# A change to a kernel

A Trainium2 kernel in raw Bass. Each change is traced through the code before it is run; then its result is given, and at the end why.

## The inputs

From the reference program:

~~~python
D_MODEL = 1024
BATCH = 1
SEQ = 512
DEPTH = 1
DEC_BATCH = 8
DEC_SEQ = 4
PAST_LEN = 2048
PAGE_SIZE = 128
HEAD_DIM = 64
POOL_WINDOWS = (2, 4, 8, 16)
POOL_GROUP = D_MODEL // 16
POOL_WIDTH = POOL_GROUP * len(POOL_WINDOWS)
POOL_BUF = max(POOL_WINDOWS) - 1
NSA_HEADS = D_MODEL // 128
NSA_KV_HEADS = 2
NSA_HPG = NSA_HEADS // NSA_KV_HEADS
NSA_WIDTH = NSA_HEADS * HEAD_DIM
KV_WIDTH = 2 * NSA_KV_HEADS * HEAD_DIM
CMP_BLOCK = 32
CMP_STRIDE = 16
SLC_BLOCK = 64
SLC_TOPK = 16
WINDOW = 512
SEL_Q_BLOCK = 32
WIN_Q_BLOCK = 128
MEM_TOKENS = 256
MEM_HEADS = 4
MEM_WIDTH = MEM_HEADS * HEAD_DIM
NUM_BUCKETS = 32
MAX_DISTANCE = 128
N_EXPERTS = 32
TOP_K = 4
D_FF = D_MODEL
SWIGLU_ALPHA = 1.702
SWIGLU_LIMIT = 7.0
MOE_BLOCK = 64
N_BRANCH = 3
EPS = 1e-6
IN_SPLITS = (POOL_WIDTH, NSA_WIDTH, MEM_WIDTH, KV_WIDTH, KV_WIDTH, KV_WIDTH, 3 * NSA_HEADS, N_BRANCH * D_MODEL)
D_IN = sum(IN_SPLITS)
SCALE = HEAD_DIM ** -0.5
kernel_name = "hybrid_pool_nsa_memxattn_moe_step"
~~~

The reference program's inputs, by name, type and shape:

~~~text
x_prompt: float32 [1, 512, 1024]
x_sample: float32 [8, 4, 1024]
cache_cmp_kv: float32 [1, 160, 128, 2, 2, 64]
cache_slc_kv: float32 [1, 160, 128, 2, 2, 64]
cache_win_kv: float32 [1, 8, 512, 2, 2, 64]
cache_mem_kv: float32 [1, 8, 256, 2, 4, 64]
state_pool: float32 [1, 8, 15, 256]
page_table: int32 [8, 16]
mem_prompt: float32 [1, 256, 1024]
rel_bias: float32 [32, 8]
norm1_g: float32 [1, 1024]
w_in: float32 [1, 1024, 4888]
nsa_qk_norm: float32 [1, 4, 64]
mem_qk_norm: float32 [1, 2, 64]
cmp_w: float32 [1, 2, 32, 64, 64]
cmp_pe: float32 [1, 2, 32, 64]
pool_w: float32 [1, 4, 64, 64]
pool_scale: float32 [1, 256]
mem_norm_g: float32 [1, 1024]
w_mem_kv: float32 [1, 1024, 512]
w_up_pool: float32 [1, 256, 1024]
w_up_nsa: float32 [1, 512, 1024]
w_up_mem: float32 [1, 256, 1024]
w_out: float32 [1, 1024, 1024]
norm2_g: float32 [1, 1024]
router_w: float32 [1, 1024, 32]
router_b: float32 [1, 32]
w_gu: float32 [1, 32, 1024, 2048]
b_gu: float32 [1, 32, 2048]
w_down: float32 [1, 32, 1024, 1024]
b_down: float32 [1, 32, 1024]
~~~

## The kernel

This version passes the check below. Parts that the changes do not touch are left out, as marked.

~~~python
import math
from contextlib import ExitStack
import numpy as np
import concourse.bass as bass
from concourse import mybir
F32 = mybir.dt.float32
BF16 = mybir.dt.bfloat16
I32 = mybir.dt.int32
U32 = mybir.dt.uint32
ALU = mybir.AluOpType
ACT = mybir.ActivationFunctionType
AX = mybir.AxisListType.X
# ... lines 13 to 17 left out
NT = 5
ROWS = [128, 128, 128, 128, 32]
KD = D // 128
# ... lines 21 to 36 left out
WTOK = 1560
# ... lines 38 to 55 left out
def shape_constants():
# ... lines 57 to 72 left out
    c["c_before"] = np.triu(np.ones((128, 128), np.float32), 1)
# ... lines 74 to 126 left out
def lay_out(a):
# ... lines 128 to 138 left out
    f["w_tok"] = np.concatenate([q, w[:, qm0:c0], w[:, s0:s0 + 128], w[:, w0:w0 + 128], w[:, c0:s0],
# ... lines 140 to 191 left out
def build_program(nc, i, o, stop_after=99):
    ctx = ExitStack()
    with ctx:
        of_phase = []
        def sem(name):
            of_phase.append(nc.alloc_semaphore(name=name))
            return of_phase[-1]
# ... lines 199 to 207 left out
        psum = ctx.enter_context(nc.psum_tensor("psum", [128, 8, 512], F32))
# ... lines 209 to 222 left out
        def bank(b, n=1):
            return psum[:, b] if n == 1 else psum[:, b:b + n]
        ident = take(128)
        ones = take(128)
# ... lines 227 to 231 left out
        sumsq, root, rinv = take(8), take(8), take(8)
# ... lines 233 to 238 left out
        hT = take(KD, NTOK)
        gates = take(NT, 24)
        oT_at = cursor[0]
        oT_nsa = take(4, NTOK)
        oT_mem = take(2, NTOK)
        oT_pool = take(2, NTOK)
        tail_base = cursor[0]
        qT = take(4, NTOK)
        qmT = take(2, NTOK)
        ksT = take(NTOK)
        kwT = take(NTOK)
        kmT = take(2, MEM)
        v_slc = take(NT, 128)
        v_win = take(NT, 128)
        zm = take(2, 512)
        kcT = take(NS + 1, 128)
        v_cmp = take(NS + 1, 128)
        phase_base = cursor[0]
        mT = take(KD, MEM)
        w_tok = take(KD, WTOK)
        w_mem = take(KD, 512)
        w_u_at = cursor[0]
        w_u = take(KD, 256)
        mem = take(2, D)
        xT = take(2, D)
        zt = arena[:, oT_at:oT_at + 2 * WTOK].rearrange("p (b n) -> p b n", b=2)
        zsq = take(D)
        gain_rows = take(1408)
        ss16, rt16, ri16 = take(16), take(16), take(16)
# ... lines 268 to 274 stand in the diff
        table = [arena[:, a:a + BIASL] for a in at_words]
        scr_desc = scratch("scr_desc", [8, 128 * BIASL])
        cursor[0] = phase_base
        page_row = take(NS * PAGES, dt=U32)
        after_pages = cursor[0]
        u_prompt = take(2, 16 + NP_TOK)
        u_sample = take(2, NS, 16 + TS)
        sum_a = take(2, 16 + NP_TOK)
        sum_b = take(2, 16 + NP_TOK)
        ssum_a = take(2, NS, 16 + TS)
        ssum_b = take(2, NS, 16 + TS)
        dT = take(2, NTOK)
        inv_count = take(2, NP_TOK)
        w_pool = take(2, 128)
        hist = take(256)
        u_rows = take(2, 256)
        u_new = take(2, NS * TS)
        early_base = cursor[0]
        gain_kc = take(128)
        w_cmp = take(2, 8, 128)
        pe_cmp = take(2, 8, 2)
        sub_rows = take(2, ROWF)
        early_end = cursor[0]
        assert early_end <= w_u_at
        s_cw = lasting("s_cw")
        s_pg = sem("s_pg")
        s_ix = sem("s_ix")
        page_list = sub_rows[:, 1, 0:NS * PAGES].bitcast(I32)
        s_sub = [lasting(f"s_sub{n}") for n in range(3)]
        s_subw = [lasting(f"s_subw{n}") for n in range(3)]
        s_const = sem("s_const")
        s_gain = sem("s_gain")
        s_rel, s_rp = sem("s_rel"), sem("s_rp")
# ... lines 308 to 313 stand in the diff
        s_pool = sem("s_pool")
        s_root = sem("s_root")
        s_gc = sem("s_gc")
        s_xT = [sem(f"s_xT{n}") for n in range(7)]
        s_xn = sem("s_xn")
        s_fix = sem("s_fix")
        s_tp = sem("s_tp")
        s_hT = sem("s_hT")
        s_zp = sem("s_zp")
        s_ze = sem("s_ze")
        s_sq = sem("s_sq")
        s_ss = sem("s_ss")
        s_rt = sem("s_rt")
        s_zn = sem("s_zn")
        s_vc = sem("s_vc")
        s_gn = sem("s_gn")
        s_zo = [sem(f"s_zo{n}") for n in range(2)]
        s_mo = sem("s_mo")
        s_tq = sem("s_tq")
        s_te = sem("s_te")
        s_cp = sem("s_cp")
        s_up = sem("s_up")
        s_ue = sem("s_ue")
        s_pl = sem("s_pl")
        s_uz = sem("s_uz")
        s_ht = sem("s_ht")
        s_he = sem("s_he")
        s_uo = sem("s_uo")
        s_dT = sem("s_dT")
# ... lines 343 to 354 left out
        rows_of = lambda n: ROWS[n] if n < NT else 128
        src = lambda n: x[0:rows_of(n), n, :] if n < NT else mem[:, n - NT, :]
        dstT = lambda n: hT[:, :, 128 * n:128 * n + rows_of(n)] if n < NT else mT[:, :, 128 * (n - NT):128 * (n - NT) + 128]
# ... lines 358 to 374 left out
        def bf16_parts(link, pool, parts, rest, part_f32):
            for part in range(3):
                q = slice(32 * part, 32 * part + 32)
# ... lines 378 to 386 left out
        SP_PAGES, ACT_PAGES, POOL_PAGES = range(0, 7), range(7, 10), range(10, PAGES)
        def load_page(eng, dst, table, s, pg, sem):
            at = PAGES * s + pg
            first = eng.value_load(page_row[0:1, at:at + 1], min_val=0, max_val=n_rows - 128)
            eng.dma_start(dst, i[table][bass.ds(first, 128)]).then_inc(sem, 16)
        def gather_page(pool, dst, table, s, pg, sem):
            at = PAGES * s + pg
            pool.indirect_dma_start(dst, None, i[table], bass.IndirectOffsetOnAxis(page_row[:, at:at + 1], 0)).then_inc(sem, 16)
        def load_sub(eng, s, pgs):
            for pg in pgs:
                load_page(eng, page_of(sub_buf(s), pg), "cache_cmp", s, pg, s_sub[s % 3])
        def gather_sub(pool, s):
            for pg in POOL_PAGES:
                gather_page(pool, page_of(sub_buf(s), pg), "cache_cmp", s, pg, s_subw[s % 3])
        with nc.Block() as block:
            @block.sync
            def _(sp):
                def load_x(n):
                    r = rows_of(n)
                    from_ = i["x_all"][128 * n:128 * n + r] if n < NT else i["mem"][128 * (n - NT):128 * (n - NT) + 128]
                    sp.dma_start(src(n), from_).then_inc(s_x[n], 16)
                def load_turned(n):
                    r = rows_of(n)
                    if n >= 2:
                        sp.wait_ge(s_hT, n - 1)
                    sp.dma_start(xT[:, n % 2, 0:KD * r], i["x_turned"][n, :, 0:KD * r]).then_inc(s_xT[n], 16)
                w = i["w_tok"].rearrange("(k p) n -> p k n", p=128)
                def load_w_tok(c):
                    a, b = CH[c]
# ... lines 416 to 422 stand in the diff
                load_x(1)
                load_turned(1)
                load_w_tok(1)
                for part in range(3):
                    sp.dma_start(rel_rest[32 * part:32 * part + 32], i["rel_bias"]).then_inc(s_rel, 16)
                for c in range(2, 4):
                    load_w_tok(c)
                sp.dma_start(gain_rows, i["gain_rows"].partition_broadcast(128).rearrange("p a n -> p (a n)")
                             ).then_inc(s_gain, 16)
                for n in range(2, 7):
                    load_x(n)
                for n in range(2, 4):
                    load_turned(n)
                sp.dma_start(w_mem, i["w_mem"].rearrange("(k p) n -> p k n", p=128)).then_inc(s_wmem, 16)
                sp.dma_start(w_u, i["w_u"].rearrange("(k p) n -> p k n", p=128)).then_inc(s_wmem, 16)
                sp.dma_start(desc_b[0:97].bitcast(I32), i["c_dist_desc"]).then_inc(s_oh, 16)
                sp.dma_start(asc_b[0:97].bitcast(I32), i["c_dist_asc"]).then_inc(s_oh, 16)
                sp.dma_start(out_ws[:, 0:508], i["cache_win"][:, 4:512]).then_inc(s_cp, 16)
                sp.dma_start(out_ps[:, 0:11], i["state_pool"][:, 4:15]).then_inc(s_cp, 16)
                load_turned(4)
                for n in range(NT):
                    r = ROWS[n]
                    z = zt[0:r, n % 2]
                    sp.wait_ge(s_zn, n + 1)
                    sp.wait_ge(s_ze, 4 * n + 4)
                    if n < 4:
                        oc, os_, ow = tok_rows(out_cp, n), tok_rows(out_sp, n), tok_rows(out_wp, n)
                        sp.dma_start(ow[:, 0:128], z[:, 896:1024]).then_inc(s_zo[n % 2], 16)
                        sp.dma_start(ow[:, 128:256], z[:, 1408:1536]).then_inc(s_zo[n % 2], 16)
# ... lines 452 to 462 left out
                sp.dma_start(out_mp.rearrange("(m p) c -> p m c", p=128), zm).then_inc(s_mo, 16)
                sp.wait_ge(s_zp, 22)
                sp.dma_start(page_list, i["page_list"].partition_broadcast(128).rearrange("p a n -> p (a n)")).then_inc(s_pg, 16)
                sp.dma_start(inv_count, i["c_inv_count"].rearrange("p (k t) -> p k t", k=2)).then_inc(s_pl, 16)
                sp.dma_start(w_pool, i["w_pool"].rearrange("k p n -> p k n")).then_inc(s_pl, 16)
                sp.dma_start(hist[0:120], i["state_pool"].rearrange("s t c -> (s t) c")).then_inc(s_pl, 16)
                sp.dma_start(w_cmp, i["w_cmp"].rearrange("p (c j m) -> p c j m", c=2, j=8)).then_inc(s_cw, 16)
                sp.dma_start(pe_cmp, i["pe_cmp"].rearrange("p (c j r) -> p c j r", c=2, j=8)).then_inc(s_cw, 16)
                sp.dma_start(gain_kc, i["gain_rows"][:, 1280:1408].partition_broadcast(128)
                             .rearrange("p a n -> p (a n)")).then_inc(s_cw, 16)
                sp.wait_ge(s_ix, 1)
                load_sub(sp, 0, range(0, 10))
                for h in range(NH):
                    if h in BY_DVE:
                        sp.wait_ge(s_td, BY_DVE.index(h) + 1)
                    else:
                        sp.wait_ge(s_ta, by_act(h))
                    sp.dma_start(scr_desc[h].rearrange("(p m) -> p m", p=128), table[h]).then_inc(s_tw, 16)
                    load_sub(sp, 1, range(h + h // 3, h + 1 + (h + 1) // 3) if h < 7 else range(9, 10))
                sp.wait_ge(s_he, 4)
                sp.dma_start(out_pp, u_rows[0:15, 0]).then_inc(s_uo, 16)
                sp.dma_start(out_ps[:, 11:15], u_rows[0:32, 1]).then_inc(s_uo, 16)
                sp.wait_ge(s_zo[0], 16 * 15)
                sp.wait_ge(s_zo[1], 16 * 10)
                sp.wait_ge(s_mo, 16)
                sp.wait_ge(s_cp, 32)
                sp.wait_ge(s_uo, 32)
                sp.wait_ge(s_tw, 16 * NH)
            @block.scalar
# ... lines 492 to 498 stand in the diff
                    act.activation(root[0:r, n:n + 1], sumsq[0:r, n:n + 1], ACT.Sqrt, bias=eps[0:r],
                                   scale=1.0 / D).then_inc(s_root, 1)
                def evacuate(n):
                    r = ROWS[n]
                    if n >= 2:
                        act.wait_ge(s_zo[n % 2], 80 * (n // 2))
                        act.wait_ge(s_tq, 2 * n - 2)
                        act.wait_ge(s_vc, n - 1)
                    if n == NT - 1:
                        act.wait_ge(s_zp, 4 * n + 3)
                        for j in range(4):
                            ins = act.activation(zt[0:r, n % 2, 384 * j:384 * j + 384], bank(2)[32 * j:32 * j + 32, 0:384], ACT.Copy)
                            if j:
                                ins.then_inc(s_ze, 1)
                    for c, (a, b) in enumerate(CH):
                        if n == NT - 1 and c < 3:
                            continue
                        act.wait_ge(s_zp, 4 * n + c + 1)
                        if n == 0:
                            act.wait_ge(s_xn, 1)
                            act.activation(zt[0:r, 0, a:b], bank(2 + c)[0:r, 0:b - a], ACT.Copy, scale=rinv[0:r, 0:1]).then_inc(s_ze, 1)
                        else:
                            act.activation(zt[0:r, n % 2, a:b], bank(2 + c)[0:r, 0:b - a], ACT.Copy).then_inc(s_ze, 1)
                def evacuate_mem(m):
                    act.wait_ge(s_zp, 21 + m)
                    act.activation(zm[:, m], bank(2 + m), ACT.Copy).then_inc(s_ze, 1)
                def roots(n):
                    r = rows_of(n)
                    act.wait_ge(s_ss, n + 1)
                    act.activation(rt16[0:r], ss16[0:r], ACT.Sqrt, bias=eps[0:r], scale=1.0 / HD).then_inc(s_rt, 1)
                def heads_out(n):
                    r = ROWS[n]
                    t = slice(128 * n, 128 * n + r)
                    act.wait_ge(s_tq, 2 * n + 1)
                    act.activation(qT[:, :, t], bank(6)[:, 0:4 * r].rearrange("p (a b) -> p a b", a=4), ACT.Copy,
                                   scale=QSCALE).then_inc(s_te, 1)
                    act.wait_ge(s_tq, 2 * n + 2)
                    b7 = bank(7)[:, 0:4 * r].rearrange("p (a b) -> p a b", a=4)
                    act.activation(qmT[:, :, t], b7[:, 0:2], ACT.Copy, scale=QSCALE).then_inc(s_te, 1)
                    act.activation(ksT[:, t], b7[:, 2], ACT.Copy).then_inc(s_te, 1)
                    act.activation(kwT[:, t], b7[:, 3], ACT.Copy).then_inc(s_te, 1)
                def keys_out(m):
# ... lines 541 to 548 stand in the diff
                    if n >= 2:
                        heads_out(n - 2)
                for m in range(2):
                    evacuate_mem(m)
                    roots(NT + m)
                    heads_out(NT - 2 + m)
                for m in range(2):
                    keys_out(m)
                def table_out(h):
                    act.wait_ge(s_tb, h + 1)
                    act.activation(table[h], table_psum(h), ACT.Copy).then_inc(s_ta, 1)
                act.wait_ge(s_uz, 1)
                for k in range(2):
                    act.wait_ge(s_up, 2 * k + 1)
                    act.activation(u_prompt[:, k, 16:16 + HALF], bank(2 + 2 * k)[:, 0:HALF], ACT.Copy).then_inc(s_ue, 1)
                    if k == 0:
                        act.wait_ge(s_bc, 1)
                        act.activation(bias_cmp_p.rearrange("p h m -> p m h"),
                                       bank(0)[:, 0:8 * SHIFTS].rearrange("p (m h) -> p m h", h=8), ACT.Copy).then_inc(s_bce, 1)
                    act.wait_ge(s_up, 2 * k + 2)
                    b = bank(3 + 2 * k)
                    act.activation(u_prompt[:, k, 16 + HALF:], b[:, 0:NP_TOK - HALF], ACT.Copy).then_inc(s_ue, 1)
                    act.activation(u_sample[:, k, :, 16:], b[:, NP_TOK - HALF:HALF].rearrange("p (s t) -> p s t", t=TS),
                                   ACT.Copy).then_inc(s_ue, 1)
                    act.activation(u_new[:, k], b[:, NP_TOK - HALF:HALF], ACT.Copy).then_inc(s_ue, 1)
                    for h in (1, 3, 4) if k == 0 else (5, 6, 7):
                        table_out(h)
                for k in range(2):
                    act.wait_ge(s_ht, k + 1)
                    act.activation(u_sample[:, k, :, 1:16], bank(6 + k)[:, 0:120].rearrange("p (s t) -> p s t", t=15),
                                   ACT.Copy).then_inc(s_he, 1)
                act.wait_ge(s_ht, 3)
                act.activation(u_rows[0:15, 0], bank(0)[0:15, 0:256], ACT.Copy).then_inc(s_he, 1)
                act.wait_ge(s_ht, 4)
                act.activation(u_rows[0:32, 1], bank(1)[0:32, 0:256], ACT.Copy).then_inc(s_he, 1)
                for h in range(2):
                    for k in range(2):
                        act.wait_ge(s_pp, 2 * h + k + 1)
                        act.activation(oT_pool[:, k, h * HALF:(h + 1) * HALF], bank(2 + 2 * k + h)[:, 0:HALF], ACT.Copy,
                                       scale=psc[:, k:k + 1]).then_inc(s_po, 1)
            @block.vector
            def _(dve):
                link = linked(dve, s_dve, [0])
                dve.memset(ones, 1.0).then_inc(s_ones, 1)
                dve.memset(eps, EPS).then_inc(s_ones, 1)
                dve.memset(rel_parts[96:97], NEG).then_inc(s_r97, 1)
                def norm(n):
# ... lines 596 to 606 stand in the diff
                    dve.tensor_tensor(dstT(n), xT[:, n % 2].rearrange("p (k t) -> p k t", k=KD),
                                      g1c.unsqueeze(2).to_broadcast([128, KD, 128]), ALU.mult).then_inc(s_hT, 1)
# ... lines 609 to 626 stand in the diff
                    heads = 16 if n < NT else 4
                    z = zt[0:r, n % 2, 0:D] if n < NT else zm[:, n - NT, 0:256]
                    g = gain_rows[0:r, 0:D] if n < NT else gain_rows[0:r, D:D + 256]
                    zh = z.rearrange("p (h d) -> p h d", d=HD)
                    dve.wait_ge(s_sq, n + 1)
                    dve.tensor_reduce(ss16[0:r, 0:heads], zsq[0:r, 0:heads * HD].rearrange("p (h d) -> p h d", d=HD),
                                      AX, ALU.add).then_inc(s_ss, 1)
                    dve.wait_ge(s_rt, n + 1)
                    link(dve.reciprocal(ri16[0:r, 0:heads], rt16[0:r, 0:heads]))
# ... lines 636 to 654 stand in the diff
                dve.wait_ge(s_zp, 22)
                dve.memset(u_prompt[:, :, 0:16], 0.0).then_inc(s_uz, 1)
                dve.wait_ge(s_rp, 12)
                dve.wait_ge(s_r97, 1)
                dve.tensor_copy(rel97[0:97], rel_parts[0:97].unsqueeze(2).to_broadcast([97, 8, 128])).then_inc(s_r97, 1)
                dve.wait_ge(s_pg, 16)
                dve.tensor_scalar(page_row, page_list, float(PAGE), cols[:, 0:1], ALU.mult, ALU.add).then_inc(s_ix, 1)
                for h in BY_DVE:
                    dve.wait_ge(s_tb, h + 1)
                    dve.tensor_copy(table[h], table_psum(h)).then_inc(s_td, 1)
                dve.wait_ge(s_pl, 48)
                dve.wait_ge(s_uz, 1)
                us, sa, sb_ = u_sample, ssum_a, ssum_b
                W = 16 + NP_TOK
                WS = 16 + TS
                for k in range(2):
                    u, a, b = u_prompt[:, k], sum_a[:, k], sum_b[:, k]
                    dve.wait_ge(s_ue, 4 * k + 4)
                    link(dve.tensor_tensor(a[:, 1:W], u[:, 1:W], u[:, 0:W - 1], ALU.add))
                    link(dve.tensor_tensor(b[:, 3:W], a[:, 3:W], a[:, 1:W - 2], ALU.add))
                    if k:
                        link(dve.tensor_tensor(a[:, 7:W], b[:, 7:W], b[:, 3:W - 4], ALU.add))
                        link(dve.tensor_tensor(b[:, 15:W], a[:, 15:W], a[:, 7:W - 8], ALU.add))
                    link(dve.tensor_copy(a[64:128, 16:W], b[64:128, 16:W]))
                    link(dve.tensor_tensor(a[:, 16:W], a[:, 16:W], inv_count[:, k], ALU.mult))
                    dve.tensor_tensor(dT[:, k, 0:NP_TOK], a[:, 16:W], u[:, 16:W], ALU.subtract).then_inc(s_dT, 1)
                dve.wait_ge(s_he, 2)
                for k in range(2):
                    x_, y_, z_ = us[:, k], sa[:, k], sb_[:, k]
# ... lines 684 to 691 left out
                    for h in range(2):
                        q = slice(64 * h, 64 * h + 64)
                        link(dve.tensor_scalar(z_[q, :, 16:WS], y_[q, :, 16:WS], 1.0 / (2, 4, 8, 16)[2 * k + h], None, ALU.mult))
                    dve.tensor_tensor(dT[:, k, NP_TOK:].rearrange("p (s t) -> p s t", t=TS), z_[:, :, 16:WS],
                                      x_[:, :, 16:WS], ALU.subtract).then_inc(s_dT, 1)
            @block.gpsimd
            def _(pool):
                pool.wait_ge(s_rel, 48)
                bf16_parts(linked(pool, s_rp, [0]), pool, rel_parts, rel_rest, rel_part)
                for n in range(NT + 2):
                    r = rows_of(n)
                    if n:
                        pool.wait_ge(s_ss, n)
                    if n == 0:
                        pool.wait_ge(s_root, 7)
                    if n < NT:
                        pool.wait_ge(s_ze, 4 * n + 2)
                        z = zt[0:r, n % 2, 0:D]
                        pool.tensor_tensor(zsq[0:r], z, z, ALU.mult).then_inc(s_sq, 1)
                        pool.wait_ge(s_ze, 4 * n + 3)
                        pool.tensor_copy(v_slc[0:r, n], zt[0:r, n % 2, 1280:1408])
                        pool.tensor_copy(v_win[0:r, n], zt[0:r, n % 2, 1408:1536]).then_inc(s_vc, 1)
                    else:
                        pool.wait_ge(s_ze, 16 + n)
                        z = zm[:, n - NT, 0:256]
                        pool.tensor_tensor(zsq[:, 0:256], z, z, ALU.mult).then_inc(s_sq, 1)
                pool.wait_ge(s_zp, 22)
                pool.wait_ge(s_ix, 1)
                for s in range(2):
                    gather_sub(pool, s)
            @block.tensor
            def _(pe):
# ... lines 724 to 734 stand in the diff
                    if n == NT - 1:
                        pe.wait_ge(s_ze, 4 * n - 3)
                        for k in range(KD):
                            for j in range(4):
# ... lines 739 to 745 stand in the diff
                            mm = pe.matmul(bank(5)[0:r, 0:b - a], dstT(n)[:, k], w_tok[:, k, a:b], start=(k == 0), stop=(k == KD - 1))
                        mm.then_inc(s_zp, 1)
# ... lines 748 to 764 stand in the diff
                        pe.wait_ge(s_ze, 19)
# ... lines 766 to 773 stand in the diff
                        r = ROWS[n]
                        z = zt[0:r, n % 2]
                        if n:
                            pe.wait_ge(s_te, 4 * n - 3)
                        for p in range(4):
                            mm = pe.transpose(bank(6)[:, p * r:(p + 1) * r], z[:, p * 128:p * 128 + 128], ident[0:r, 0:r])
                        mm.then_inc(s_tq, 1)
                        if n:
                            pe.wait_ge(s_te, 4 * n)
                        for p in range(4):
                            mm = pe.transpose(bank(7)[:, p * r:(p + 1) * r], z[:, 512 + p * 128:640 + p * 128],
                                              ident[0:r, 0:r])
                        mm.then_inc(s_tq, 1)
                    else:
                        pe.wait_ge(s_te, 20 + n - NT)
                        for p in range(2):
                            mm = pe.transpose(bank(7)[:, p * 128:(p + 1) * 128], zm[:, n - NT, p * 128:p * 128 + 128], ident)
                        mm.then_inc(s_tq, 1)
                for n in range(1, 7):
                    project(n - 1)
                    if n >= 3:
                        heads(n - 3)
                project(6)
                for n in range(4, 7):
                    heads(n)
                def bias_table(h):
                    if h == 1:
                        pe.wait_ge(s_bce, 1)
                    elif h >= 2 and h - 2 in BY_DVE:
# ... lines 803 to 806 left out
                    pe.matmul(bank(b0), rel97[0:97, h], desc_b[0:97, 0:512], start=True, stop=True)
                    pe.matmul(bank(b1)[:, 0:BIASL - 512], rel97[0:97, h], desc_b[0:97, 512:], start=True, stop=True
# ... lines 809 to 830 left out
                for k in range(2):
                    pe.transpose(bank(6 + k)[:, 0:120], hist[0:120, k * 128:k * 128 + 128], ident[0:120, 0:120]
                                 ).then_inc(s_ht, 1)
                pe.wait_ge(s_ue, 8)
                for k in range(2):
                    mm = pe.transpose(bank(0)[0:15, k * 128:k * 128 + 128], u_prompt[:, k, 16 + NP_TOK - 15:], ident)
                mm.then_inc(s_ht, 1)
                for k in range(2):
                    mm = pe.transpose(bank(1)[0:32, k * 128:k * 128 + 128], u_new[:, k], ident)
# ... lines 840 to 956 left out
        with nc.Block() as block:
# ... lines 958 to 995 left out
            def _(act):
# ... lines 997 to 1002 left out
                for r in range(2):
                    q = slice(64 * r, 64 * r + 64)
# ... lines 1005 to 1021 left out
                def blocks_in(s, c):
# ... lines 1023 to 1027 left out
                    for r in range(2):
                        q = slice(64 * r, 64 * r + 64)
# ... lines 1030 to 1068 left out
            def _(dve):
                link = linked(dve, s_d2, [0])
                dve.tensor_tensor(both_halves, ident[:, 0:64], ident[:, 64:128], ALU.add).then_inc(s_bh, 1)
                dve.wait_ge(s_cw, 48)
                cp = dve.tensor_copy
                def after(s):
# ... lines 1075 to 1082 left out
                    link(dve.tensor_tensor(heads(kn[0:n]), heads(bank(6)[0:n, 0:128]),
                                           kc_ri[0:n].unsqueeze(2).to_broadcast([n, 2, HD]), ALU.mult))
# ... lines 1085 to 1094 left out
            def _(pe):
# ... lines 1096 to 1102 left out
                def tokens(c):
# ... lines 1104 to 1108 left out
                    for q in range(4):
                        if c:
                            pe.wait_ge(s_kv[q], 1)
                        for jj in range(2):
                            for g in range(2):
                                at = 2 * jj + g
                                mm = pe.transpose(bank(q)[:, at * n:(at + 1) * n], rows[:, c, 2 * q + jj, g], ident[0:n, 0:n])
# ... lines 1116 to 1145 left out
                def keys(s):
# ... lines 1147 to 1152 left out
                    pe.transpose(bank(7)[:, 0:n], kn[0:n], ident[0:n, 0:n]).then_inc(s_kt, 1)
# ... lines 1154 to 1181 left out
        C, M, S, W_ = range(4)
# ... lines 1183 to 1211 left out
        with nc.Block() as block:
# ... lines 1213 to 1233 left out
            def _(pool):
                blocks_of = lambda ap: ap.rearrange("p (j k) -> p j k", j=32)
                def mask_blocks(r):
                    pool.wait_ge(d_pk, r + 1)
                    pool.tensor_tensor(blocks_of(scores[:, 0:PAST]), blocks_of(bias_slc),
                                       pick[:, r, 3, 0:32].unsqueeze(2).to_broadcast([128, 32, 64]),
# ... lines 1240 to 1255 left out
            def _(act):
# ... lines 1257 to 1282 left out
                def heads_out(r):
                    filled(act, 6, "o", r)
                    for g in range(2):
                        q = slice(64 * g, 64 * g + 64)
# ... lines 1287 to 1290 left out
                def memory_out(r):
                    b = bank_of("om", r)
                    filled(act, b, "om", r)
                    for mp in range(2):
                        for m2 in range(2):
                            q = slice(64 * m2, 64 * m2 + 64)
# ... lines 1297 to 1317 left out
            def _(dve):
# ... lines 1319 to 1321 left out
                for t in range(TS):
                    q = slice(32 * t, 32 * t + 32)
                    dst = rel_rows[q].rearrange("b (s h t) -> b t s h", s=4, t=TS)[:, t]
                    dve.tensor_copy(dst, rel4[q].unsqueeze(1).to_broadcast([32, 4, 8])).then_inc(s_rr, 1)
                link(dve.memset(q_rows, 0.0))
                link(dve.memset(qm_rows, 0.0))
                for g in range(2):
                    q = slice(64 * g, 64 * g + 64)
# ... lines 1330 to 1332 left out
                for mp in range(2):
                    for m2 in range(2):
                        q = slice(64 * m2, 64 * m2 + 64)
# ... lines 1336 to 1341 left out
                dve.tensor_tensor(bias_new, mask_new, bank(6)[:, 0:32].unsqueeze(1).to_broadcast([128, 2, 32]),
# ... lines 1343 to 1360 left out
                def importance(r):
# ... lines 1362 to 1367 left out
                    dve.tensor_copy(p_exp[0:NCMP_S, r].rearrange("n (s p q) -> n s p q", s=4, p=4),
                                    p_s.unsqueeze(2).to_broadcast([NCMP_S, 4, 4, 8])).then_inc(d_px, 1)
# ... lines 1370 to 1477 left out
            def _(pe):
                rows_of_seq = [slice(32 * s, 32 * s + 32) for s in range(4)]
# ... lines 1480 to 1528 left out
                def turn_compressed(r):
                    pe.wait_ge(d_pn, r + 1)
                    to_fill(pe, 4 + r, "c", r)
                    pe.transpose(bank(4 + r)[0:NCMP_S, 0:128], p_cmp[:, r, 0:NCMP_S], ident).then_inc(full[4 + r], 1)
# ... lines 1533 to 1542 left out
                def turn_memory(r):
# ... lines 1544 to 1546 left out
                    for a in range(2):
                        mm = pe.transpose(bank(6)[:, 128 * a:128 * a + 128], sc_m[:, 128 * a:128 * a + 128], ident)
# ... lines 1549 to 1558 left out
                def turn_selected(r):
                    pe.wait_ge(d_ex, exp_no(S, r))
                    for q in range(4):
                        to_fill(pe, 4 + q, "p", r, q)
                        for a in range(4):
                            at = 128 * (4 * q + a)
                            mm = pe.transpose(bank(4 + q)[:, 128 * a:128 * a + 128], scores[:, at:at + 128], ident)
                        mm.then_inc(full[4 + q], 1)
                    to_fill(pe, 1, "pn", r)
                    pe.transpose(bank(1)[0:32, 0:128], scores[:, PAST:], ident).then_inc(full[1], 1)
# ... lines 1569 to 1582 left out
                def turn_window(r):
                    pe.wait_ge(d_ex, exp_no(W_, r))
                    to_fill(pe, 4, "w", r)
                    for a in range(4):
                        mm = pe.transpose(bank(4)[:, 128 * a:128 * a + 128], sc_w[:, 128 * a:128 * a + 128], ident)
                    mm.then_inc(full[4], 1)
                    to_fill(pe, 0, "wn", r)
                    pe.transpose(bank(0)[0:32, 0:128], new_sc[:, r, 1], ident).then_inc(full[0], 1)
# ... lines 1591 to 1601 left out
                def turn_rows(r):
                    emptied(pe, 2 + r, "sv", r)
                    to_fill(pe, 6, "o", r)
                    pe.transpose(bank(6)[:, 0:128], o_rows[:, r], ident).then_inc(full[6], 1)
                def turn_memory_rows(r):
# ... lines 1607 to 1609 left out
                    for mp in range(2):
                        mm = pe.transpose(bank(b)[:, 128 * mp:128 * mp + 128], om_rows[:, r, 128 * mp:128 * mp + 128], ident)
# ... lines 1612 to 1699 left out
        with nc.Block() as block:
# ... lines 1701 to 1713 left out
            def _(pool):
                for i_q, (n, p) in enumerate(q_steps):
# ... lines 1716 to 1718 left out
                    if kind == MEMB:
                        pool.tensor_tensor(mem_probs(n), mem_probs(n), c[:, 0:4].unsqueeze(2).to_broadcast([128, 4, MEM]),
                                           ALU.mult).then_inc(a_pr, 1)
                    elif kind == CMP:
                        pool.tensor_tensor(compact(n), compact(n), c.rearrange("q (g p) -> q g p", g=2).unsqueeze(3)
                                           .to_broadcast([128, 2, 4, NCMP_P]), ALU.mult).then_inc(a_pr, 1)
# ... lines 1725 to 1777 left out
            def _(dve):
# ... lines 1779 to 1786 left out
                def scores_of(i_q, g):
# ... lines 1788 to 1798 left out
                    elif kind == CMP and g == 0:
# ... lines 1800 to 1810 left out
                        dve.tensor_tensor(sc, sc, best4.unsqueeze(3).to_broadcast([128, 2, 4, NCMP_P]),
# ... lines 1812 to 1851 left out
            def _(pe):
                def queries(i_q):
# ... lines 1854 to 1856 left out
                    tok = slice(128 * t, 128 * t + 128)
# ... lines 1858 to 1862 left out
                    halves = [slice(64 * g, 64 * g + 64) for g in range(2)]
# ... lines 1864 to 1882 left out
                def turn(j):
# ... lines 1884 to 1886 left out
                    for g in range(2):
                        if j:
                            pe.wait_ge((a_ta, a_td)[g], j)
                        for k in range(4):
# ... lines 1891 to 1897 left out
                            mm = pe.transpose(bank(4 + g)[0:rows, 128 * k:128 * k + 128], src, ident)
# ... lines 1899 to 1960 left out
        before = take(128)
# ... lines 1962 to 2038 left out
        with nc.Block() as block:
            @block.sync
            def _(sp):
# ... lines 2042 to 2058 left out
                sp.dma_start(ring[0], weights(slice(0, 1), 0)).then_inc(e_in[0], 16)
                for n in range(NT):
                    if n == NT - 2:
                        sp.wait_ge(x_p, 2 * NT)
                        sp.wait_ge(g_mx, 24)
                        sp.dma_start(ring[1], weights(slice(0, 1), 1)).then_inc(e_in[1], 16)
# ... lines 2065 to 2069 left out
            def _(pool):
# ... lines 2071 to 2078 left out
                link(pool.tensor_tensor(hot_gate.rearrange("p n k e -> p (n k) e"), hot.rearrange("p n k e -> p (n k) e"),
                                        g4.rearrange("p n k -> p (n k)").unsqueeze(2).to_broadcast([128, NT * TOPK, NE]),
# ... lines 2081 to 2106 left out
            def _(dve):
# ... lines 2108 to 2135 left out
                def norm2(n):
                    r = ROWS[n]
                    dve.wait_ge(x_rt, n + 1)
                    link(dve.reciprocal(rinv[0:r, n:n + 1], root[0:r, n:n + 1]))
# ... lines 2140 to 2143 left out
                    dve.scalar_tensor_tensor(x2n[0:r, n % 2], x[0:r, n], rinv[0:r, n:n + 1], g2_row[0:r], ALU.mult, ALU.mult
                                             ).then_inc(x_n, 1)
                def to_hT2(n):
# ... lines 2147 to 2149 left out
                    for h in range(2):
                        dve.wait_ge(x_tp, 2 * n + h + 1)
                        dve.tensor_tensor(hT2[:, n % 2, 4 * h:4 * h + 4, 0:r],
                                          bank(4 + h)[:, 0:4 * r].rearrange("p (a b) -> p a b", a=4),
                                          g2c[:, 4 * h:4 * h + 4].unsqueeze(2).to_broadcast([128, 4, r]), ALU.mult
# ... lines 2155 to 2161 left out
                def logits_in(n):
                    r = ROWS[n]
                    dve.wait_ge(x_lg, n + 1)
                    dve.scalar_tensor_tensor(logit[0:r, n], bank(6)[0:r, 0:NE], rinv[0:r, n:n + 1], router_b[0:r], ALU.mult, ALU.add
# ... lines 2166 to 2193 left out
                dve.tensor_tensor(eg, best[:, :, 0:TOPK], best[:, :, 0:1].to_broadcast([128, NT, TOPK]), ALU.subtract
# ... lines 2195 to 2199 left out
                link(dve.tensor_tensor(flat3(hot), iota32.unsqueeze(1).to_broadcast([128, NT * TOPK, NE]),
                                       flat(best_f).unsqueeze(2).to_broadcast([128, NT * TOPK, NE]), ALU.is_equal))
# ... lines 2202 to 2205 left out
                link(dve.tensor_tensor(g4, eg, eg_sum.unsqueeze(2).to_broadcast([128, NT, TOPK]), ALU.mult))
# ... lines 2207 to 2211 left out
                link(dve.tensor_tensor_scan(ends, ones[:, 0:NE], nblk, 0.0, ALU.mult, ALU.add))
# ... lines 2213 to 2217 left out
                dve.tensor_copy(ebw[0:NBLK + 1], eb[0:NBLK + 1, 0:1].to_broadcast([NBLK + 1, 128])).then_inc(r_eb, 1)
                dve.tensor_copy(n_used[:, 0:1], ends[:, NE - 1:NE])
                dve.wait_ge(r_rank, 1)
                link(dve.tensor_tensor(comb, bank(5)[:, 0:NT * NE].rearrange("p (n e) -> p n e", n=NT),
                                       base_.unsqueeze(1).to_broadcast([128, NT, NE]), ALU.add))
                for n in range(NT):
                    ins = dve.tensor_tensor(hot_any[:, n], hot[:, n], comb[:, n].unsqueeze(1).to_broadcast([128, TOPK, NE]),
# ... lines 2225 to 2237 left out
                for n in range(NT):
# ... lines 2239 to 2241 left out
                    wide = lambda ap, w: ap.unsqueeze(2).to_broadcast([r, TOPK, w])
                    link(dve.tensor_tensor(hot_blk[0:r, s, :, 1], iota128[0:r, 0:NBLK + 1].unsqueeze(1).to_broadcast([r, TOPK, NBLK + 1]),
                                           wide(blk_f[0:r, n], NBLK + 1), ALU.is_equal))
                    dve.tensor_tensor(hot_slot[0:r, s], iota128[0:r, 0:SLOTS].unsqueeze(1).to_broadcast([r, TOPK, SLOTS]),
# ... lines 2246 to 2264 left out
            def _(pe):
                pe.wait_ge(s_hT_again, 16)
                for u in range(24):
# ... lines 2268 to 2271 left out
                    halves = [slice(h * HALF, (h + 1) * HALF) for h in range(2)]
# ... lines 2273 to 2305 left out
                def turn_x(n):
                    r = ROWS[n]
                    for h in range(2):
# ... lines 2309 to 2311 left out
                        for k in range(4):
                            mm = pe.transpose(bank(4 + h)[:, k * r:(k + 1) * r], x[0:r, n, (4 * h + k) * 128:(4 * h + k + 1) * 128],
                                              ident[0:r, 0:r])
# ... lines 2315 to 2350 left out
                pe.matmul(bank(6)[:, 64:65 + NBLK], ebw[0:NBLK + 1], ident[0:NBLK + 1, 0:NBLK + 1], start=True, stop=True
                          ).then_inc(r_ebp, 1)
                pe.wait_ge(r_gm, 3)
                for n in range(NT):
                    r = ROWS[n]
                    out = bank(2)[0:32, 128 * n:128 * n + r] if n < 4 else bank(3)[0:32, 0:r]
                    mm = pe.transpose(out, gmat[0:r, n], ident[0:r, 0:r])
# ... lines 2358 to 2435 left out
        with nc.Block() as block:
            @block.sync
            def _(sp):
                sp.dma_start(ring[2], weights(slice(0, 1), 2)).then_inc(e_in[2], 16)
# ... lines 2440 to 2481 left out
            def _(pool):
                def gather(b):
                    pool.tensor_copy(row_from[:, 0:G].unsqueeze(1), slot_from[:, bass.ds(b, 1)]).then_inc(e_ix, 1)
# ... lines 2485 to 2494 left out
                with pool.Fori(0, NBLK // 9) as nine:
                    with pool.If(9 * nine < blocks):
                        with pool.Fori(0, 9) as one:
                            b = 9 * nine + one
                            with pool.If(b < blocks):
                                pool.wait_ge(e_xT, b + 1)
                                gather(b + 1)
                                pool.tensor_copy(cur_gate[:, 0:G].unsqueeze(1), slot_gate[:, bass.ds(b, 1)]).then_inc(e_ir, 1)
                                pool.tensor_copy(row_to[:, 0:G].unsqueeze(1), slot_row[:, bass.ds(b, 1)]).then_inc(e_ir, 1)
# ... lines 2504 to 2546 left out
            def _(dve):
# ... lines 2548 to 2550 left out
                def to_bias_of(b):
                    dve.tensor_copy(bias_of[0:96], e_match[0:96, bass.ds(b, 1)].to_broadcast([96, 32])).then_inc(e_bs, 1)
# ... lines 2553 to 2601 left out
                for h in range(2):
                    half = slice(512 * h, 512 * h + 512)
                    dve.wait_ge(y_half[h], 16)
                    for k in range(TOPK):
                        ins = dve.tensor_tensor(x_end(ORDER[-1])[:, half], x_end(ORDER[-1])[:, half], four(ORDER[-1])[:, k, half], ALU.add)
# ... lines 2607 to 2697 left out
~~~

## The check

Each version is built for the chip and then run in the instruction-level simulator with its race detector on. The run must end, and the outputs must be finite and agree with the reference within bounds. A version can fail by a data race, a semaphore race, a deadlock, NaN or inf, wrong values, a read of memory that it has not written, or a refusal by the build. The simulator fills memory that was never written with NaN and refuses most reads of bytes that still belong to an earlier tile.

## Change 1, to the kernel above

~~~diff
--- before.py
+++ after.py
@@ -268,7 +268,8 @@
         desc_b = take(BIASL // 2, dt=I32).bitcast(BF16)
         asc_b = take(CMPL // 2, dt=I32).bitcast(BF16)
         rel97 = take(8, 128, dt=BF16)
-        diag = rel97.rearrange("p a b -> p (a b)").bitcast(F32).rearrange("p (s n) -> p s n", s=4)[:, 0:2]
+        diag = rel97.rearrange("p a b -> p (a b)").bitcast(F32).rearrange("p (s n) -> p s n", s=4)
+        root_bank = lambda n: bank(n // 4)[:, 128 * (n % 4):128 * (n % 4) + rows_of(n)]
         assert cursor[0] <= 53000 - 8 * SHIFTS
         mem_at, zsq_at, gain_at = 44454, 48550, 49574
         at_words = [mem_at + BIASL * h for h in range(6)] + [zsq_at + 256, gain_at]
@@ -308,6 +309,7 @@
         s_ones = sem("s_ones")
         s_x = [sem(f"s_x{n}") for n in range(7)]
         s_wtok = [sem(f"s_wtok{c}") for c in range(4)]
+        s_wt0 = sem("s_wt0")
         s_wmem = sem("s_wmem")
         s_act = sem("s_act")
         s_dve = sem("s_dve")
@@ -416,7 +418,9 @@
                     sp.dma_start(w_tok[:, :, a:b], w[:, :, a:b]).then_inc(s_wtok[c], 16)
                 sp.dma_start(gain_cols, i["gain_cols"]).then_inc(s_gc, 16)
                 load_turned(0)
-                load_w_tok(0)
+                for half in range(2):
+                    q = slice(4 * half, 4 * half + 4)
+                    sp.dma_start(w_tok[:, q, 0:512], w[:, q, 0:512]).then_inc(s_wtok[0] if half else s_wt0, 16)
                 load_x(0)
                 for dst, name in ((ident, "c_ident"), (cols[:, 0:5], "c_cols"), (iota32, "c_iota32")):
                     sp.dma_start(dst, i[name]).then_inc(s_const, 16)
@@ -492,7 +496,7 @@
             def _(act):
                 link = linked(act, s_act, [0])
                 act.wait_ge(s_ones, 2)
-                for n in range(7):
+                def mean_square(n):
                     r = rows_of(n)
                     act.wait_ge(s_x[n], 16)
                     link(act.activation(zsq[0:r], src(n), ACT.Square, accum_out=sumsq[0:r, n:n + 1]))
@@ -541,8 +545,13 @@
                     act.wait_ge(s_tq, 11 + m)
                     act.activation(kmT[:, :, 128 * m:128 * m + 128],
                                    bank(7)[:, 0:256].rearrange("p (a b) -> p a b", a=2), ACT.Copy).then_inc(s_te, 1)
+                for n in range(4):
+                    mean_square(n)
                 for n in range(NT):
                     evacuate(n)
+                    if n == 0:
+                        for m in range(4, 7):
+                            mean_square(m)
                     roots(n)
                     act.wait_ge(s_ze, 4 * n + 4)
                     act.activation(gates[0:ROWS[n], n], zt[0:ROWS[n], n % 2, 1536:WTOK], ACT.Sigmoid).then_inc(s_gn, 1)
@@ -596,11 +605,11 @@
                     r = rows_of(n)
                     dve.wait_ge(s_root, n + 1)
                     link(dve.reciprocal(rinv[0:r, n:n + 1], root[0:r, n:n + 1]))
-                    if n >= 2:
-                        dve.wait_ge(s_tp, n - 1)
+                    if n >= 4:
+                        dve.wait_ge(s_tp, n - 3)
                     if n == 0:
                         dve.wait_ge(s_const, 48)
-                    dve.tensor_scalar(diag[0:r, n % 2, 0:r], ident[0:r, 0:r], rinv[0:r, n:n + 1], None, ALU.mult).then_inc(s_xn, 1)
+                    dve.tensor_scalar(diag[0:r, n % 4, 0:r], ident[0:r, 0:r], rinv[0:r, n:n + 1], None, ALU.mult).then_inc(s_xn, 1)
                 def gained(n):
                     dve.wait_ge(s_xT[n], 16)
                     dve.wait_ge(s_gc, 16)
@@ -609,18 +618,16 @@
                 def rooted(n):
                     dve.wait_ge(s_zp, 4)
                     dve.wait_ge(s_tp, n + 1)
-                    dve.tensor_tensor(dstT(n), dstT(n), bank(n % 2)[:, 0:128].unsqueeze(1).to_broadcast([128, KD, 128]),
+                    dve.tensor_tensor(dstT(n), dstT(n), root_bank(n).unsqueeze(1).to_broadcast([128, KD, 128]),
                                       ALU.mult).then_inc(s_fix, 1)
                 def to_hT(n):
                     r = rows_of(n)
                     g = g1c if n < NT else gmc
                     dve.wait_ge(s_tp, n + 1)
                     dve.wait_ge(s_xT[n], 16)
-                    if n == 2:
-                        dve.wait_ge(s_fix, 1)
                     for k in range(KD):
                         ins = dve.scalar_tensor_tensor(dstT(n)[:, k], xT[:, n % 2, r * k:r * k + r], g[:, k:k + 1],
-                                                       bank(n % 2)[:, 0:r], ALU.mult, ALU.mult)
+                                                       root_bank(n), ALU.mult, ALU.mult)
                     ins.then_inc(s_hT, 1)
                 def head_norm(n):
                     r = rows_of(n)
@@ -636,19 +643,21 @@
                     link(dve.tensor_tensor(zh, zh, ri16[0:r, 0:heads].unsqueeze(2).to_broadcast([r, heads, HD]), ALU.mult))
                     dve.tensor_tensor(z, z, g, ALU.mult).then_inc(s_zn, 1)
                 gained(0)
-                norm(0)
-                norm(1)
+                for n in range(2):
+                    norm(n)
                 to_hT(1)
-                for n in range(2, 7):
-                    if n == 2:
-                        rooted(0)
+                for n in range(2, 4):
                     norm(n)
-                    if n >= 3:
-                        to_hT(n - 1)
+                rooted(0)
+                for n in range(4, 6):
+                    norm(n)
+                for n in range(3, 7):
+                    to_hT(n - 1)
+                    if n == 3:
+                        norm(6)
                     if n == 3:
                         dve.wait_ge(s_gain, 16)
-                    if n >= 3:
-                        head_norm(n - 3)
+                    head_norm(n - 3)
                 to_hT(6)
                 for n in range(4, 7):
                     head_norm(n)
@@ -724,11 +733,7 @@
                 def spread_root(n):
                     r = rows_of(n)
                     pe.wait_ge(s_xn, n + 1)
-                    if n >= 2:
-                        pe.wait_ge(s_hT, n - 1)
-                    if n == 2:
-                        pe.wait_ge(s_fix, 1)
-                    pe.matmul(bank(n % 2)[:, 0:r], ones[0:r], diag[0:r, n % 2, 0:r], start=True, stop=True).then_inc(s_tp, 1)
+                    pe.matmul(root_bank(n), ones[0:r], diag[0:r, n % 4, 0:r], start=True, stop=True).then_inc(s_tp, 1)
                 def project(n):
                     r = rows_of(n)
                     pe.wait_ge(s_hT, n + 1)
@@ -739,7 +744,6 @@
                                 mm = pe.matmul(bank(2)[32 * j:32 * j + 32, 0:384], dstT(n)[:, k], w_tok[:, k, 384 * j:384 * j + 384],
                                                start=(k == 0), stop=(k == KD - 1), tile_position=(0, 32 * j))
                         mm.then_inc(s_zp, 3)
-                        spread_root(n + 1)
                         pe.wait_ge(s_ze, 4 * n)
                         a, b = CH[3]
                         for k in range(KD):
@@ -748,17 +752,17 @@
                     elif n < NT:
                         for c, (a, b) in enumerate(CH):
                             if n == 0:
-                                pe.wait_ge(s_wtok[c], 16)
+                                pe.wait_ge(s_wtok[c] if c else s_wt0, 16)
                             if n:
                                 pe.wait_ge(s_ze, 4 * n - 3 + c)
                             for k in range(KD):
+                                if n == c == 0 and k == KD // 2:
+                                    pe.wait_ge(s_wtok[0], 16)
                                 mm = pe.matmul(bank(2 + c)[0:r, 0:b - a], dstT(n)[:, k], w_tok[:, k, a:b],
                                                start=(k == 0), stop=(k == KD - 1))
                             mm.then_inc(s_zp, 1)
-                            if n == c == 0:
-                                spread_root(0)
-                            if c == 0:
-                                spread_root(n + 1)
+                            for m in {(0, 0): (0, 1), (1, 0): (2, 3), (1, 2): (4, 5), (2, 0): (6,)}.get((n, c), ()):
+                                spread_root(m)
                     else:
                         if n == NT:
                             pe.wait_ge(s_wmem, 32)
@@ -766,8 +770,6 @@
                         for k in range(KD):
                             mm = pe.matmul(bank(2 + n - NT), dstT(n)[:, k], w_mem[:, k], start=(k == 0), stop=(k == KD - 1))
                         mm.then_inc(s_zp, 1)
-                        if n == NT:
-                            spread_root(n + 1)
                 def heads(n):
                     pe.wait_ge(s_zn, n + 1)
                     if n < NT:
~~~

### Trace

1. The hunks in diff order.
- `diag` takes all four 128-word slots of `rel97`; the new `root_bank(n)` puts n=0..3 in PSUM bank 0 and n=4..6 in bank 1, at columns `128 * (n % 4)`.
- New semaphore `s_wt0`; the load of `w_tok[:, :, 0:512]` is split by k into two DMAs, one on `s_wt0` and one on `s_wtok[0]`.
- ScalarE: the loop becomes `mean_square(n)`, called for 0..3, then for 4..6 after `evacuate(0)`.
- VectorE: `norm` uses slot n%4 and waits `s_tp` n-3 from n=4; `rooted` and `to_hT` read `root_bank`; the `s_fix` wait in `to_hT` goes; the call order changes.
- TensorE: `spread_root` loses its `s_hT` and `s_fix` waits; spreads are issued at (0,0): 0,1; (1,0): 2,3; (1,2): 4,5; (2,0): 6; `project(0)` waits the split load.

2. `diag` size. `rel97 = take(8, 128, dt=BF16)` is 1024 bf16 values, 512 fp32 words, so four slots of 128 fit exactly. Slot reuse: norm(4) overwrites slot 0 after `s_tp >= 1`, norm(5) slot 1 after 2, norm(6) slot 2 after 3. Each wait covers the spread that read that slot. The later `rel97` write follows `s_zp >= 22`, which is after every spread. This closes.

3. Split weight load. `evacuate(4)` copies 4 x 384 columns in place of chunks 0..2, and gpsimd reads z[0:1024] after two chunks, which agrees with chunk 0 being 0:512. Half 0 (k 0..3) raises `s_wt0`, half 1 raises `s_wtok[0]`, each by 16 from one DMA, so neither count mixes two transfers. In `project(0)`, c=0, PE waits `s_wt0` first and `s_wtok[0]` at k=4. Later projections are behind these on the same queue. This closes.

4. ScalarE reorder. Can it stall? `evacuate(0)` waits `s_zp` 1..4 and `s_xn` 1. Those need gained(0), the loads, and norm(0), norm(1), hence `s_root` 2, which the first four `mean_square` calls supply. Then mean_square(4..6) brings `s_root` to 7, before `roots(0)` waits `s_ss` 1. Gpsimd waits `s_root` 7 before writing `zsq`, so ScalarE's Square output there is finished. This closes.

5. Deadlock over the new VectorE order: gained(0), norm 0, 1, to_hT(1), norm 2, 3, rooted(0), norm 4, 5, to_hT(2), norm(6), head_norm(0).
- PE (0,0): spreads 0 and 1 need `s_xn` 2, already ahead on VectorE.
- to_hT(1) needs `s_tp` 2, raised there. project(1) needs `s_hT` 2, from gained(0) and to_hT(1).
- PE (1,0): spreads 2 and 3 need `s_xn` 4, given before rooted(0).
- rooted(0) needs `s_zp` 4, from project(0), and `s_tp` 1.
- PE (1,2): spreads 4 and 5 need `s_xn` 6; norm(4) needs `s_root` 5, available after evacuate(0), which needs only `s_zp` 4.
- project(2) needs `s_hT` 3 from to_hT(2) (`s_tp` 3). Its c=0 needs `s_ze` 5, from evacuate(1), behind roots(0), behind head_norm(0), which needs `s_sq` 1, hence `s_root` 7. Nothing there needs spread 6, which waits `s_xn` 7 from norm(6), ahead of head_norm(0).
- to_hT(6) needs `s_tp` 7, raised at (2,0).
No cycle. The `load_turned` calls for 5 and 6 stand in left-out lines; the printed order of `to_hT` against `head_norm` for them is as before.

6. Values and shapes. `root_bank(4)` is 32 columns, matching r=32 in `to_hT(4)`. `rooted(0)` gets 128 columns, broadcast over KD=8. Each spread is one matmul with `start=True`; by the Trainium skill's PSUM page this clears bits over the whole bank, not data, so column 0:128 survives spreads 1..3. No open accumulation group lives in banks 0 or 1 in this stretch. Values hold if accesses do not collide.

7. Bank 0 between VectorE and TensorE. Is rooted(0)'s read ordered against spread 2 and spread 3? The read is `root_bank(0)`, bank 0 columns 0:128, all partitions. The writes are bank 0 columns 256:384 and 384:512, all partitions. Before spread 2, PE waits:
- in project(1), `s_hT >= 2`, met by to_hT(1), which precedes rooted(0) on VectorE;
- `s_ze >= 1`, from ScalarE's evacuate(0), which does not depend on rooted(0);
- in `spread_root(2)`, `s_xn >= 3`, and in `spread_root(3)`, `s_xn >= 4`, from norm(2) and norm(3), both issued before rooted(0).
The removed `pe.wait_ge(s_fix, 1)` was one order in this direction; the other, spread 2's wait for `s_xn` 3 from norm(2), went when rooted(0) moved behind norm(2) and norm(3). In the other direction rooted(0) waits only `s_zp >= 4` and `s_tp >= 1`; both are met before spread 2. So nothing orders the pair either way.

8. Does the column split save it? The Trainium skill's PSUM page says that two engines touching the same bank and 32-partition quadrant at once collide, even at disjoint columns, and that guarding must be by bank and quadrant, not by address. Here both accesses cover all four quadrants of bank 0. Two schedules: if VectorE is quick, rooted(0) ends during the eight c=0 matmuls of project(1); if VectorE lags behind those matmuls, norm(3) opens spread 3 just as rooted(0) starts. The second is a real overlap.

9. Other places of the same kind. to_hT(2) starts at `s_tp >= 3` and reads bank 0 while spread 3, issued right after spread 2, may write bank 0. norm(4) and norm(5) lie between but wait only `s_tp` 1 and 2, so no semaphore orders them. to_hT(4) at `s_tp >= 5` reads bank 1 with spread 5 next on PE, and to_hT(5) at `s_tp >= 6` reads bank 1, unordered with spread 6 by its own wait. For spread 6, project(2)'s `s_hT` 3 and `s_xn` 7 come from to_hT(2) and norm(6), before to_hT(5), so neither orders it; to_hT(5) comes after head_norm(1), whose `s_sq` 2 needs `s_ze` 6, from project(1) only. to_hT(1) against spread 2 does close, through `s_hT >= 2`.

10. Later use of banks 0 and 1: project(6) waits `s_hT` 7, after all reads here, so the bias tables are safe.

11. Weighing. The weight split, `diag` slots, ScalarE order and progress all close. The remaining fault is the unordered same-bank pair, first rooted(0) against spreads 2 and 3, then to_hT(2) against spread 3. The missing order holds on every schedule, while a physical overlap depends on timing. A detector that works by bytes or by actual overlap could let it through, since columns are disjoint. The forecast is a race report of PSUM bank conflict.

Verdict before the run: it fails with a data race (chance of passing: 36 in 100).

### Result

The version failed with a data race.

~~~text
PsumBankConflict: PSUM bank conflict (core 0): DVE READ(psum) and the earlier PE WRITE(psum) both use PSUM bank 0, partitions 0-31, and nothing orders them: the earlier instruction is PE instruction #44 and engine DVE is only synchronized with PE instructions through #34.
Prior Instruction I-1012 :  PE Matmult wait:S[s_xn]>=4 out=[dt.float32@psum_set+384:[[4096, 128], [1, 128]]] in=[dt.float32@arena_set+52246:[[53000, 128], [1, 128]], dt.float32@arena_set+128:[[53000, 128], [1, 128]]] start_tensor_calc=True stop_tensor_calc=True tile_size=(128, 128) tile_position=(0, 0)  update:S[s_tp]++1
Current Instruction I-667 : DVE TensorTensor wait:S[s_tp]>=1 out=[dt.float32@arena_set+5486:[[53000, 128], [544, 8], [1, 128]]] in=[dt.float32@arena_set+5486:[[53000, 128], [544, 8], [1, 128]], dt.float32@psum_set:[[4096, 128], [0, 8], [1, 128]]] op=AluOpType.mult  update:S[s_fix]++1
~~~

## Trying a fix

Step 7 found this: DVE I-667 is `rooted(0)`, known only through PE #34, while PE #44 is spread 3 at +384 in bank 0. `rooted(0)` needs `s_tp` 4, covering `to_hT(2)` too; step 9's bank 1 reads need 7, at `to_hT(4)`.

~~~diff
--- before.py
+++ after.py
@@ -618,5 +618,5 @@
                 def rooted(n):
                     dve.wait_ge(s_zp, 4)
-                    dve.wait_ge(s_tp, n + 1)
+                    dve.wait_ge(s_tp, 4)
                     dve.tensor_tensor(dstT(n), dstT(n), root_bank(n).unsqueeze(1).to_broadcast([128, KD, 128]),
                                       ALU.mult).then_inc(s_fix, 1)
@@ -624,5 +624,5 @@
                     r = rows_of(n)
                     g = g1c if n < NT else gmc
-                    dve.wait_ge(s_tp, n + 1)
+                    dve.wait_ge(s_tp, n + 1 if n < 4 else 7)
                     dve.wait_ge(s_xT[n], 16)
                     for k in range(KD):
~~~

Every read of bank 0 after `to_hT(1)` now follows spread 3, and every read of bank 1 follows spread 6. The risk is a deadlock. Spreads 2 and 3 need `s_hT` 2, `s_ze` 1 and `s_xn` 4, all ahead of `rooted(0)`; spread 6 needs `s_hT` 3, `s_ze` 5 and `s_xn` 7, none behind `to_hT(4)`. A fault in left-out lines remains possible, but a pass is likely. Chance of passing: 90 in 100.

The patched version passed the check.

The pass confirms that the two raised waits suffice. They cure the fault. `rooted(0)` can no longer overlap spreads 2 and 3, nor `to_hT(4)` spread 6; the batched spreads stay. "step 9's bank 1 reads need 7" is too wide: `to_hT(5)` already followed spread 6 through `head_norm(2)`. The `to_hT` hunk was not tested alone, and the patched version was not run on a chip.

## Why change 1 failed

The rule is the checker's, and the Trainium skill's PSUM page states it too: two engines on one bank and quadrant must be ordered, even at disjoint columns. Before the change the roots alternated between banks 0 and 1, `pe.wait_ge(s_fix, 1)` held spread 2 behind `rooted(0)`, and each later spread n waited for `s_hT` n-1.

On a chip an overlap would be harmful: the PSUM page reports PSUM_COLLISION and wrong reads. Whether these two overlap there is not run.

The trace in hindsight. Steps 7 and 8 decided it, naming `rooted(0)` against spreads 2 and 3.

Step 9 is false in part. It leaves `to_hT(5)` and spread 6 unordered, because PE's two waits do not order them and `to_hT(5)` "comes after head_norm(1)". Those clauses are true, but the conclusion is not: `to_hT(5)` also follows `head_norm(2)`, whose `s_rt` 3 lies behind `evacuate(2)` and `s_zp` 12, past spread 6. Its "to_hT(4) at `s_tp >= 5` reads bank 1 with spread 5 next on PE" is ordered too: `head_norm(1)` waits `s_rt` 2, behind `s_zp` 8. The open bank 1 pair was `to_hT(4)` with spread 6, which the step missed.

`to_hT(2)` against spread 3 stands; in the patched version `rooted(0)`, ahead of it on VectorE, waits `s_tp` 4, and the missed pair is closed by `s_tp` 7 at `to_hT(4)`.

The result settles the doubt about disjoint columns: the checker objects. Step 3 rests partly on left-out `CH`.

To carry over. When a change packs more results into one PSUM bank or drops waits, list the accesses of different engines to each bank and 32-partition quadrant, and find an order for every pair, whatever the columns. Follow transitive waits through the other engines before calling a pair unordered.
